# A change to a kernel

A Trainium2 kernel in Tile. Each change is traced through the code before it is run; then its result is given, and at the end why.

## The inputs

From the reference program:

~~~python
D_MODEL = 1024
BATCH = 1
SEQ = 512
DEPTH = 2
N_A = DEPTH // 2
N_B = DEPTH - N_A
HEAD_DIM = 64
MIX_WIDTH = D_MODEL
MEM_HEADS = 4
MEM_WIDTH = MEM_HEADS * HEAD_DIM
MEM_LEN = 256
CONV_CH = MIX_WIDTH - MEM_WIDTH
CONV_K = 3
NSA_HEADS = CONV_CH // HEAD_DIM
NSA_KV_GROUPS = 2
NSA_HPG = NSA_HEADS // NSA_KV_GROUPS
N_BRANCH = 3
NSA_Q_WIDTH = NSA_HEADS * HEAD_DIM
NSA_GATE_WIDTH = NSA_HEADS * N_BRANCH
CMP_LEN = 32
CMP_STRIDE = 16
CMP_HIDDEN = 256
SEL_BLOCK = 64
SEL_TOPK = 16
N_LOCAL_SEL = 2
WINDOW = 512
Q_BLOCK = 128
REL_BUCKETS = 32
REL_MAX_DIST = 1024
FF_DIM = 4 * D_MODEL
EPS = 1e-6
NEG = -1e30
FORCE_SCORE = 1e4
N_MIXERS = 2
N_MLA_LAYERS = (DEPTH + 1) // 2
N_DIFF_LAYERS = DEPTH // 2
MLA_NOPE = 128
MLA_ROPE = 64
MLA_V = 128
MLA_HEADS = D_MODEL // MLA_V
MLA_Q_LORA = 384
MLA_KV_LORA = 256
MLA_ROPE_THETA = 10000.0
DIFF_HEAD_DIM = 64
DIFF_HEADS = D_MODEL // (2 * DIFF_HEAD_DIM)
DIFF_ROT_DIM = DIFF_HEAD_DIM // 4
ROPE_THETA = 500000.0
D_FF = 4 * D_MODEL
def setup_inputs(seed=0):
    out = dict(first_inputs(seed))
    for name, value in second_inputs(seed + 1).items():
        if name != "x":
            out[name + "_2"] = value
    return out
def setup_inputs(seed=0):
    import zlib
    import numpy as np
    out = dict(_drawn_inputs(seed))
    spreads = {}
    factors = {'b_q_gain': 7.32,
     'kv_norm': 2.912,
     'k_gain': 7.903,
     'cmp_pos': 3.498,
     'mem_norm': 7.072,
     'mem_q_gain': 8.0,
     'mem_k_gain': 8.0,
     'mla_q_norm_2': 8.0,
     'mla_kv_norm_2': 8.0,
     'diff_lambda_q1_2': 3.583,
     'diff_lambda_q2_2': 8.0,
     'diff_lambda_k2_2': 8.0,
     'diff_subln_2': 21.617}
    for name, (base, spread) in spreads.items():
        noise = np.random.default_rng([zlib.crc32(name.encode()), seed]).standard_normal(out[name].shape)
        drawn = base * np.exp(spread * noise) if base else spread * noise
        out[name] = __import__('jax').numpy.asarray(drawn.astype(out[name].dtype))
    for name, factor in factors.items():
        out[name] = (out[name] * factor).astype(out[name].dtype)
    return out
~~~

## The kernel

This version passes the check below. Parts that the changes do not touch are left out, as marked.

~~~python
import math
from contextlib import ExitStack
import numpy as np
import concourse.bass as bass
import concourse.tile as tile
from concourse import mybir
from concourse._compat import with_exitstack
FT = mybir.dt.float32
FR = mybir.dt.float32r
I32 = mybir.dt.int32
AF = mybir.ActivationFunctionType
OP = mybir.AluOpType
# ... lines 13 to 17 left out
D = 1024
# ... lines 19 to 24 left out
MT = 4
@with_exitstack
def model_kernel(ctx: ExitStack, tc: tile.TileContext, I, out, tap=lambda *a: None, stop=0):
    nc = tc.nc
    cst = ctx.enter_context(tc.tile_pool(name="cst", bufs=1))
    strm = ctx.enter_context(tc.tile_pool(name="strm", bufs=3))
    prs = ctx.enter_context(tc.tile_pool(name="prs", bufs=6))
    big = ctx.enter_context(tc.tile_pool(name="big", bufs=6))
    wrk = ctx.enter_context(tc.tile_pool(name="wrk", bufs=5))
    sml = ctx.enter_context(tc.tile_pool(name="sml", bufs=22))
    psp = ctx.enter_context(tc.tile_pool(name="psp", bufs=3, space=PSUM))
# ... lines 36 to 39 left out
        return wrk.tile([P, 1024], FT, name=name, tag="w4")
# ... lines 41 to 49 left out
        return psp.tile([P, 512], FT, name=name, tag=tag, bufs=2)
# ... lines 51 to 58 left out
    def bankF(name="pf"):
        return bank("F", name)
    def bankB(name="po"):
        return bank("O", name)
    def bankST(name="pp"):
        return bankS(name + "s"), bankT(name + "t")
# ... lines 65 to 71 left out
    def split(h, l, src, scale=None):
        if scale is None:
# ... lines 74 to 80 left out
    nc.gpsimd.affine_select(ident, ident, pattern=[[1, P]], base=0, channel_multiplier=-1,
# ... lines 82 to 85 left out
    nc.gpsimd.memset(ndiv, -1.0 / D)
    x = cst.tile([P, MT, D], FT, name="x")
    def r16(name, dtype=FR):
        return big.tile([P, 4096], dtype, name=name, tag="r16")
    def new_xT(name="xT"):
        return tuple(r16(name + c).rearrange("p (k n) -> p k n", k=8) for c in "hl")
    def bcast_row(src, off, n, name="gb"):
        t = wrk.tile([P, 1024], FT, name=name, tag="gb", bufs=2)
# ... lines 94 to 103 left out
        raw = strm.tile([P, 1024], FT, name="raw", tag="raw")
# ... lines 105 to 111 left out
    def wload(segs, ncols, gain=None):
        raw = wraw(segs)
        h, l = pair("w")
        gains = gain or [None]
        n = ncols // len(gains)
        for a, g in enumerate(gains):
            c = slice(a * n, (a + 1) * n)
            split(h[:, c], l[:, c], raw[:, c], g)
        return h, l
    def wcols(src, ld, k, c0, n, base=0):
        return wload([(0, (n,), dram(src, base + k * P * ld + c0, [[ld, P], [1, n]]))], n)
    def wblk(src, ld, k0, nk, c0, n, base=0):
        h, l = wload([(0, (nk, n), dram(src, base + k0 * P * ld + c0, [[ld, P], [P * ld, nk], [1, n]]))], nk * n)
        return (h[:, :nk * n].rearrange("p (k n) -> p k n", k=nk),
                l[:, :nk * n].rearrange("p (k n) -> p k n", k=nk))
    def wblk_segs(src, ld, k0, nk, c0, n, base=0):
        return [(0, (nk, n), dram(src, base + k0 * P * ld + c0, [[ld, P], [P * ld, nk], [1, n]]))]
    def dense_a(nK, lhs, weights, chunks, evac, tail=4, ntok=MT, late=None, ahead=3, hook=None):
        nch = len(chunks)
        dst = {}
        def alloc(t):
            if t in dst:
                return
            if nch == 2:
                if t == 0:
                    rot["S"] = rot["T"] = 0
                dst[t] = list(bankST("acc")) if t < 3 else [bankB("acc"), bankB("acc")]
            else:
                dst[t] = [bankT("acc") if t % 2 else bankS("acc")]
        W = {}
        def step(k, t, cs=range(nch)):
            alloc(t)
            wh, wl = W[k]
            lh, ll = lhs(k, t)
            for a, b, st, sp in ((lh, wh, k == 0, False), (lh, wl, False, False), (ll, wh, False, k == nK - 1)):
                for c in cs:
                    c0, c1 = chunks[c]
                    mm(dst[t][c][:, :c1 - c0], a, b[:, c0:c1], st, sp)
        head = max(0, nK - tail)
        k0 = 0
        if late is not None:
            k0 = min(ahead, nK)
            for k in range(k0):
                W[k] = weights(k)
            for t in range(ntok):
                if t == 2:
                    late()
                for k in range(k0):
                    step(k, t)
        for k in range(k0, head):
            W[k] = weights(k)
            for t in range(ntok):
                step(k, t)
        k0 = max(k0, head)
        for k in range(k0, nK):
            W[k] = weights(k)
        if hook:
            hook()
        for t in range(ntok):
            if nch == 2 and t == ntok - 1:
                for c in range(2):
                    for k in range(k0, nK):
                        step(k, t, (c,))
            else:
# ... lines 176 to 182 stand in the diff
                for k in range(nK):
                    w, xx = its[k // 4][p // 2], (xh, xl, xh)[p]
                    for m in range(2):
                        i = mm(ps[m][:, a:b], w[:, k % 4, m * P:(m + 1) * P], xx[:, k, a:b],
                               p == 0 and k == 0, p == 2 and k == nK - 1)
                        if p == 0 and k == 0:
                            firsts.append(i)
            return firsts
        def part(ps, its, a, b, after):
            firsts = []
            for m in range(2):
                for k in range(nK):
                    wh, wl = its[k // 4]
                    ch = wh[:, k % 4, m * P:(m + 1) * P]
                    cl = wl[:, k % 4, m * P:(m + 1) * P]
                    i = mm(ps[m][:, a:b], ch, xh[:, k, a:b], k == 0 and a == 0, False)
                    if k == 0:
                        if after:
                            order(i, after[m])
                        firsts.append(i)
                    mm(ps[m][:, a:b], ch, xl[:, k, a:b], False, False)
                    mm(ps[m][:, a:b], cl, xh[:, k, a:b], False, k == nK - 1)
            return firsts
        W = dict(pre or {})
        def load(u):
            if u < nU and u not in W:
                W[u] = [weights(u, k0) for k0 in range(0, nK, 4)]
        st = []
# ... lines 211 to 224 stand in the diff
                load(2)
            yield ps
        for u in range(2, nU):
            load(u)
            ps = bankST("pu")
            part(ps, W[u], 0, 512, None)
            if early:
                load(u + 1)
# ... lines 233 to 239 stand in the diff
            ks_ = slice(4 * a, 4 * a + 4)
            split(xT[0][:, ks_, ts_], xT[1][:, ks_, ts_], ps.rearrange("p (k n) -> p k n", k=4))
    def rms_rstd(src, n=D, eps=1e-6):
        sq = w4("sq")
        ss = small(1, "ss")
        nc.scalar.activation(sq[:, :n], src, AF.Square, accum_out=ss)
        return rstd_of(ss, 1, n, eps)
    def rms_norm(src, gb):
        r = rms_rstd(src)
        xn = w4("xn")
        if gb is None:
            nc.vector.tensor_scalar(xn, src, r, None, op0=OP.mult)
        else:
            nc.vector.scalar_tensor_tensor(xn, src, r, gb, op0=OP.mult, op1=OP.mult)
        return xn
    def next_xT(norm):
        box = {}
        def after(t, ps):
            if t == 0:
                box["xT"] = new_xT()
            if t > 0:
                to_xT(box["xT"], t - 1, box["src"])
            src = box["src"] = norm(t, ps)
            if t == MT - 1:
                box["late"] = lambda: to_xT(box["xT"], t, src, True)
        return after, box
    def add_res(t, ps):
        for c in range(2):
            nc.vector.tensor_add(x[:, t, c * 512:(c + 1) * 512], x[:, t, c * 512:(c + 1) * 512], ps[c])
    def layer_norm(t, ps, gb, bb, alpha=ALPHA, dst=None):
        xt = x[:, t, :]
        st = small(4, "ln")
        for c in range(2):
            xc = x[:, t, c * 512:(c + 1) * 512]
            nc.vector.scalar_tensor_tensor(xc, xc, alpha, ps[c], op0=OP.mult, op1=OP.add, accum_out=st[:, c:c + 1])
        nmu = st[:, 2:3]
        nc.vector.scalar_tensor_tensor(nmu, st[:, 0:1], st[:, 1:2], ndiv, op0=OP.add, op1=OP.mult)
        sq = w4("sq")
        nc.scalar.activation(sq, xt, AF.Square, bias=nmu, accum_out=st[:, 3:4])
        xg = w4("xg")
        nc.vector.scalar_tensor_tensor(xg, xt, nmu, gb, op0=OP.add, op1=OP.mult)
        r = rstd_of(st[:, 3:4], 1, D, 1e-5)
        for c in (slice(0, 512), slice(512, D)) if dst is not None else (slice(0, D),):
            nc.vector.scalar_tensor_tensor(xt[:, c], xg[:, c], r, bb[:, c], op0=OP.mult, op1=OP.add)
            if dst is not None:
                nc.sync.dma_start(dst[:, c], xt[:, c])
    def head_norm(dst, src, nh, eps=1e-6, np_=P):
        sq = w4("hsq")[:np_]
        nc.scalar.activation(sq[:, :nh * 64], src, AF.Square)
        ss = small(nh, "hss")[:np_]
        nc.vector.reduce_sum(ss, sq[:, :nh * 64].rearrange("p (h d) -> p h d", d=64), axis=AX.X)
        r = rstd_of(ss, nh, 64, eps)
        nc.vector.tensor_tensor(dst.rearrange("p (h d) -> p h d", d=64),
                                src.rearrange("p (h d) -> p h d", d=64),
                                r[:, :, None].to_broadcast([np_, nh, 64]), op=OP.mult)
    def dup_heads(src):
        d = w4("dup").rearrange("p (t h r d) -> p t h r d", t=MT, h=2, r=2)
        for r in range(2):
            nc.gpsimd.tensor_scalar(d[:, :, :, r, :], src.rearrange("p t (h d) -> p t h d", h=2), 1.0, 1.0,
                                    op0=OP.mult, op1=OP.mult)
        return d
    def dup_T(T, d):
# ... lines 302 to 306 left out
    def params():
# ... lines 308 to 310 left out
        for keys, src, cnt, dup in ((("mkg0", "mkg1"), "mem_k_gain", 2, 2), (("mqg0", "mqg1"), "mem_q_gain", 2, 2),
# ... lines 312 to 315 left out
            off = D if src == "mix_norm" else 0
# ... lines 317 to 319 left out
            for a, key in enumerate(keys):
                r0[key] = n + a
            n += cnt
        gps = bankB("gps")
# ... lines 324 to 341 left out
    def pipeline(units, lags, extras=None, fills=None, started=0, post=None):
# ... lines 343 to 345 left out
        for s in range(min(list(extras) + [0]), end):
            for e in extras.get(s, ()):
                e()
            for i, lag in enumerate(lags):
# ... lines 350 to 420 left out
    def mem_norms():
        gb = bcast_row(I["mem_norm"], 0, D)
# ... lines 423 to 426 left out
    def mem_kv(L, mT):
# ... lines 428 to 430 left out
        its = {}
        def weights(k):
            if k % 2 == 0:
                its[k // 2] = wblk(I["mem_w_kv"], 512, k, 2, 0, 512, base=L * D * 512)
# ... lines 435 to 437 left out
        def evac(t, ps):
            head_norm(kn[:, t, :256], ps[0][:, :256], 4)
            split(v[:, t, :, 0, :], v[:, t, :, 1, :], ps[0][:, 256:].rearrange("p (h d) -> p h d", h=4))
        dense_a(8, lambda k, t: (mT[0][:, k, t * P:(t + 1) * P], mT[1][:, k, t * P:(t + 1) * P]),
                weights, [(0, 512)], evac, ntok=2)
        def finish():
            T = bankB("mkT").rearrange("p (a n) -> p a n", a=2)
# ... lines 445 to 448 left out
            stack(kv[:, :, 0, :], kv[:, :, 1, :], T, f"mkg{L}")
            return ks, v
        return finish
    def mem_attention(L, qm, ks, v, oT):
        qs = []
        for a in range(2):
            T = bankB("mqT"), bankB("mqT")
            dup_T(T, dup_heads(qm[:, :, a * P:(a + 1) * P]))
            h, l = pair("mq")
            h, l = (v.rearrange("p (b n) -> p b n", b=2) for v in (h, l))
            for b in range(2):
                split(h[:, b, :], l[:, b, :], T[b], gcol(f"mqg{L}"))
            qs.append((h, l))
        units = []
        for i in range(0, MT, 2):
            for a in range(2):
                st = {}
                def first(i=i, a=a, st=st):
# ... lines 467 to 469 left out
                    for b in range(2):
                        sp = bankS("ms").rearrange("p (i n) -> p i n", i=2)
                        prev = None
                        for d in range(2):
                            qc = slice((i + d) * P, (i + d + 1) * P)
                            m1 = mm(sp[:, d, :], qh[:, b, qc], ks[:, 2 * a + b, :], d == 0, False)
                            if prev is not None:
# ... lines 477 to 487 left out
                def second(i=i, a=a, st=st):
# ... lines 489 to 498 left out
                    for b in range(2):
                        ob = bankB("mo")[:, :256]
# ... lines 501 to 505 left out
    def xT_lhs(xT):
        return lambda k, t: (xT[0][:, k, t * P:(t + 1) * P], xT[1][:, k, t * P:(t + 1) * P])
    def wrounds(src, ld, c0, n, key=None):
        its = {}
        nk = 1024 // n
        def weights(k):
# ... lines 512 to 519 left out
        return weights
    def mem_q(xT, weights, hook=None):
        qm = w4("qm").rearrange("p (t n) -> p t n", t=MT)
        dense_a(8, xT_lhs(xT), weights, [(0, 256)], tail=8,
                evac=lambda t, ps: head_norm(qm[:, t, :], ps[0], 4), hook=hook)
        return qm
    C2 = [(0, 512), (512, 1024)]
    def w_out(src, base, oT, after, ks=range(8)):
        lhs = xT_lhs(oT)
        dense_a(len(ks), lambda k, t: lhs(ks[k], t), lambda k: wcols(src, D, ks[k], 0, D, base=base), C2, after)
    def w_out_part(src, base, oT, ks, alpha=None):
        lhs = xT_lhs(oT)
        todo = []
        W = {}
        def load(c, k):
            if c < 2 and (c, k) not in W:
                h, l = wblk(src, D, k, 2, c * 512, 512, base=base)
                for a in range(2):
                    W[c, k + a] = h[:, a, :], l[:, a, :]
        for c in range(2):
            for t in range(MT):
                def unit(c=c, t=t):
# ... lines 542 to 546 left out
                    ps = bankF("wo")
                    for k in ks:
                        (xh, xl), (wh, wl) = lhs(k, t), W[c, k]
                        mm(ps, xh, wh, k == ks[0], False)
                        mm(ps, xh, wl, False, False)
                        mm(ps, xl, wh, False, k == ks[-1])
                    xc = x[:, t, c * 512:(c + 1) * 512]
                    if alpha is None:
# ... lines 555 to 559 left out
    def seven(buf, k0, src, base, first, alpha):
        a11, a12, a21, a22 = (buf[:, 4 * k:4 * k + 4, 256 * t:256 * t + 256] for t, k in ((0, 0), (0, 1), (1, 0), (1, 1)))
        slots = [r16("rw", FT).rearrange("p (s k n) -> p s k n", s=4, k=2) for _ in range(2)]
# ... lines 563 to 566 left out
        def load(b, kh, nh):
            for i in range(2):
                nc.sync.dma_start(b[i], dram(src, base + (k0 + 4 * kh + 2 * i) * P * D + nh * 512,
                                             [[D, P], [P * D, 2], [1, 512]]))
        def minus(dst, a, b):
            for i in range(2):
                nc.vector.tensor_sub(dst[i], a[i], b[i])
        def parts(v, k, name):
            h, l = pair(name)
            h, l = (c.rearrange("p (k n) -> p k n", k=k) for c in (h, l))
            split(h, l, v)
            return h, l
        def product(key, b, a, op, fresh, rows, cols):
            o = {}
            def operands():
                if op:
                    op()
                o["a"] = parts(st[a] if isinstance(a, str) else a, 4, "sa")
                o["b"] = [parts(v, 2, "sb") for v in b]
            def products():
                if fresh:
                    bank[key] = [(bankF if key == "A" else bankB)("s" + key) for _ in range(2)]
                ps = bank[key]
                ah, al = o["a"]
                for k in range(4):
                    bh, bl = (v[:, k % 2, :] for v in o["b"][k // 2])
                    for n, (p, q) in enumerate(((ah, bh), (ah, bl), (al, bh))):
                        for t in range(2):
                            mm(ps[t], p[:, k, t * P:(t + 1) * P], q, fresh and k == 0 and n == 0, k == 3 and n == 2)
            def evacuation():
                for t in range(2):
                    xc = x[:, 2 * rows + t, cols * 512:cols * 512 + 512]
                    if first and alpha is not None and (rows, cols) not in seen:
                        nc.vector.scalar_tensor_tensor(xc, xc, alpha, bank[key][t], op0=OP.mult, op1=OP.add)
                    else:
                        nc.vector.tensor_add(xc, xc, bank[key][t])
                seen.add((rows, cols))
            return operands, products, evacuation
        def quarter(name="sq"):
            return w4(name).rearrange("p (k n) -> p k n", k=4)
        def op5():
            minus(b11, b12, b11)
            st["s"] = quarter()
            nc.vector.tensor_add(st["s"], a21, a22)
            load(b21, 1, 0)
        def op6():
            minus(b11, b22, b11)
            nc.vector.tensor_sub(st["s"], st["s"], a11)
        def op3():
            nc.vector.tensor_sub(st["s"], a12, st["s"])
        def op7():
            minus(b12, b22, b12)
            st["s3"] = quarter()
            nc.vector.tensor_sub(st["s3"], a11, a21)
        def loads():
            load(b11, 0, 0)
            load(b12, 0, 1)
        return loads, [product("A", b11, a11, lambda: load(b22, 1, 1), True, 0, 0),
                       product("B", b11, "s", op5, True, 1, 1),
                       product("A", b11, "s", op6, False, 0, 1),
                       product("B", b22, "s", op3, False, 0, 1),
                       product("A", b12, "s3", op7, False, 1, 1),
                       product("B", b21, a12, None, True, 0, 0),
                       product("A", b21, a22, lambda: minus(b21, b21, b11), False, 1, 0)]
    def mlp(L, box, w_up, w_down, after, hook=None, tail=3, alpha=None):
# ... lines 632 to 638 stand in the diff
        r2 = None
        for u in range(16):
            if u % 4 == 0:
                if u:
                    loads, todo = seven(r2, 2 * u - 8, w_down, wd, u == 4, alpha)
                    loads()
                r2 = r16("r2", FT).rearrange("p (k n) -> p k n", k=8)
            ps = next(ups)
            rr = w4("rr").rearrange("p (a n) -> p a n", a=2)
            for m in range(2):
                nc.scalar.activation(rr[:, m, :], ps[m], AF.Relu)
                nc.vector.scalar_tensor_tensor(r2[:, (2 * u) % 8 + m, :], ps[m], 0.0, rr[:, m, :],
                                               op0=OP.max, op1=OP.mult)
            for _ in range(2 if u % 4 < 3 else 1):
                if todo:
                    operands, products, evacuation = todo.pop(0)
                    operands()
                    for e in last:
                        e()
                    products()
                    last[:] = [evacuation]
        for e in last:
            e()
        rot["on"] = True
        rs = {}
        def lhs(k, t):
            if k not in rs:
                if hook:
                    h, l = pair("r")
                    h, l = (v.rearrange("p (a n) -> p a n", a=2) for v in (h, l))
                else:
                    if k == 0:
                        rs["t"] = new_xT("r")
                    h, l = (v[:, k:k + 2, :] for v in rs["t"])
                split(h, l, r2[:, k:k + 2, :])
                rs[k], rs[k + 1] = (h[:, 0], l[:, 0]), (h[:, 1], l[:, 1])
            return rs[k][0][:, t * P:(t + 1) * P], rs[k][1][:, t * P:(t + 1) * P]
        dense_a(8, lhs, lambda k: wcols(w_down, D, 24 + k, 0, D, base=wd), C2, after, tail=tail, hook=hook)
    rope_tab = {}
    def rotary():
        rt = w4("rt")
        posi, posf, invf = rt[:, 480:484].bitcast(I32), rt[:, 484:488], rt[:, 488:528]
        nc.sync.dma_start(posi, dram(I["positions_2"], 0, [[1, P], [P, MT]]))
        nc.sync.dma_start(invf, dram(I["invf"], 0, [[0, P], [1, 40]]))
        nc.vector.tensor_copy(posf, posi)
        ang, kk, sn = (rt[:, a * 160:(a + 1) * 160] for a in range(3))
        ang3 = ang.rearrange("p (t f) -> p t f", t=MT)
        nc.vector.tensor_tensor(ang3, posf[:, :, None].to_broadcast([P, MT, 40]),
                                invf[:, None, :].to_broadcast([P, MT, 40]), op=OP.mult)
        nc.vector.tensor_scalar(kk, ang, 1.0 / TWO_PI, MAGIC, op0=OP.mult, op1=OP.add)
        nc.vector.tensor_scalar(kk, kk, MAGIC, None, op0=OP.subtract)
        c1 = 6.28125
        c2 = 0.0019350051879882812
        c3 = TWO_PI - c1 - c2
        for c in (c1, c2, c3):
            nc.vector.scalar_tensor_tensor(ang, kk, -c, ang, op0=OP.mult, op1=OP.add)
        lim = 3.1415925
        nc.vector.tensor_scalar(ang, ang, lim, -lim, op0=OP.min, op1=OP.max)
        nc.scalar.activation(sn, ang, AF.Sin)
        nc.vector.scalar_tensor_tensor(kk, ang, -1.0, ang, op0=OP.mult, op1=OP.max)
        nc.vector.tensor_scalar(kk, kk, -1.0, math.pi / 2, op0=OP.mult, op1=OP.add)
        nc.scalar.activation(kk, kk, AF.Sin)
# ... lines 701 to 725 left out
    def a_segs(u, k0):
        return wblk_segs(I["a_w_in"], 2560, k0, 4, (768, 1536, 0)[u % 3] + u // 3 * 256, 256)
    def halves(t):
        return t[0].rearrange("p (k n) -> p k n", k=4), t[1].rearrange("p (k n) -> p k n", k=4)
    for t in range(2):
        nc.sync.dma_start(x[:, t, :], I["x"][0, t * P:(t + 1) * P, :])
        if t == 0:
            gb = bcast_row(I["mix_norm"], 0, D)
    raws = [wraw(a_segs(0, k0)) for k0 in (0, 4)]
# ... lines 735 to 744 left out
    nc.scalar.dma_start(oh[0:33, :1248], I["onehot"])
    nc.gpsimd.memset(cbias, NEG)
    xT = new_xT()
    xl, rs0 = [], []
    def norm_in(t, n):
        r = rs0[t]
        xn = w4("xn")
        for c in range(n):
            cs = slice(c * (D // n), (c + 1) * (D // n))
            nc.vector.scalar_tensor_tensor(xn[:, cs], x[:, t, cs], r, gb[:, cs], op0=OP.mult, op1=OP.mult)
        xl.append(xn)
    def cut_in(t, pss, low):
        ts_ = slice(t * P, (t + 1) * P)
        for a, ps in enumerate(pss):
            ks_ = slice(4 * a, 4 * a + 4)
            src = ps.rearrange("p (k n) -> p k n", k=4)
            if low:
                nc.vector.tensor_sub(xT[1][:, ks_, ts_], src, xT[0][:, ks_, ts_].bitcast(FT))
            else:
                last = nc.scalar.activation(xT[0][:, ks_, ts_], src, AF.Copy)
        return None if low else last
    def turn_in(t):
        pss = bankST("xt")
        for a, ps in enumerate(pss):
            for k in range(4):
                c0 = (4 * a + k) * P
                i = nc.tensor.transpose(ps[:, k * P:(k + 1) * P], xl[t][:, c0:c0 + P], ident)
        return pss, i
    rs0.append(rms_rstd(x[:, 0, :]))
    norm_in(0, 2)
    rs0.append(rms_rstd(x[:, 1, :]))
    gps = bankB("gr"), bankB("gr"), bankF("gr")
    cols = (0, 512), (512, 1024), (1024, 1248)
    for ps, (c0, c1) in zip(gps, cols):
        mm(ps[0:NH, :c1 - c0], tab, oh[0:33, c0:c1], True, True)
    t0, i0 = turn_in(0)
    i1 = cut_in(0, t0, False)
    order(nc.scalar.activation(prw[0][0], raws[0], AF.Copy), i1)
    norm_in(1, 2)
    t1, i1 = turn_in(1)
    cut_in(0, t0, True)
    i2 = cut_in(1, t1, False)
    cut_in(1, t1, True)
    order(nc.scalar.activation(prw[1][0], raws[1], AF.Copy), i2)
    for n in range(2):
        i3 = nc.vector.tensor_sub(prw[n][1], raws[n], prw[n][0].bitcast(FT))
    for ps, (c0, c1) in zip(gps, cols):
        order(nc.scalar.activation(gs[:, c0:c1], ps[0:NH, :c1 - c0], AF.Copy), i2)
    nc.scalar.activation(prw[2][0], raws[2], AF.Copy)
    for t in range(2, MT):
        rs0.append(rms_rstd(x[:, t, :]))
    nc.vector.tensor_sub(prw[2][1], raws[2], prw[2][0].bitcast(FT))
    norm_in(2, 1)
    split(*prw[3], wraw(a_segs(1, 4)))
    norm_in(3, 1)
    def tables():
        pc = bankB("cb")
        for m in range(31):
            o = 640 + 16 * (30 - m)
            nc.tensor.transpose(pc[:, m * NH:(m + 1) * NH], gs[:, o:o + P], ident[0:NH, 0:NH])
        nc.vector.tensor_copy(cbias[:, :, 0:31].rearrange("p h m -> p m h"),
                              pc[:, :31 * NH].rearrange("p (m h) -> p m h", h=NH))
    pre = {u: [halves(prw[2 * u + a]) for a in range(2)] for u in range(2)}
# ... lines 808 to 814 stand in the diff
            m0["m"] = mem_norms()
        if n == 1:
            mT = r16("mT").rearrange("p (s k n) -> p s k n", s=2, k=8)
            m0["T"] = mT[:, 0], mT[:, 1]
            for t in range(2):
                to_xT(m0["T"], t, m0["m"][t])
            m0["q"] = mem_q(xT, wrounds(I["a_w_in"], 2560, 2304, 256))
        if n == 2:
            m0["kv"] = mem_kv(0, m0["T"])
        if n == 3:
            m0["u"] = mem_attention(0, m0["q"], *m0["kv"](), oT)
            m0["u"][0][0]()
        if 4 <= n <= 6:
            m0["u"][n - 3][0]()
            m0["u"][n - 4][1]()
        if n == 6:
            m0["kv1"] = mem_kv(1, m0["T"])
        if n == 7:
            m0["u"][3][1]()
            m0["kv1"] = m0["kv1"]()
            tables()
    for j in range(3):
        pc = next(zu)
        if j == 0:
            params()
        cs = w4("cs").rearrange("p (a n) -> p a n", a=2)
        for m in range(2):
            nc.scalar.activation(cs[:, m, :], pc[m], AF.Copy)
        side(3 * j)
        pu = next(zu)
        for m in range(2):
            nc.vector.tensor_tensor(cs[:, m, :], pu[m], cs[:, m, :], op=OP.mult)
        yv = w4("yv").rearrange("p (a n) -> p a n", a=2)
        for m in range(2):
            k = 2 * j + m
            nc.vector.tensor_scalar(yv[:, m, :], cs[:, m, :], gcol("conv", 12 + k), None, op0=OP.mult)
            nc.vector.scalar_tensor_tensor(yv[:, m, 1:], cs[:, m, :S - 1], gcol("conv", 6 + k), yv[:, m, 1:],
                                           op0=OP.mult, op1=OP.add)
            nc.vector.scalar_tensor_tensor(yv[:, m, 2:], cs[:, m, :S - 2], gcol("conv", k), yv[:, m, 2:],
                                           op0=OP.mult, op1=OP.add)
        side(3 * j + 1)
        pb = next(zu)
        for m in range(2):
            nc.vector.tensor_tensor(yv[:, m, :], pb[m], yv[:, m, :], op=OP.mult)
        split(oT[0][:, 2 * j:2 * j + 2, :], oT[1][:, 2 * j:2 * j + 2, :], yv)
        side(3 * j + 2)
    nc.sync.dma_start(gd, gs[:, :640])
    tap("oT0h", oT[0].bitcast(FT))
    tap("oT0l", oT[1].bitcast(FT))
    gb = bcast_row(I["mlp_norm"], 0, D)
    def res_norm(gb):
        def norm(t, ps):
            add_res(t, ps)
            return rms_norm(x[:, t, :], gb)
        return norm
    after, box = next_xT(res_norm(gb))
    w_out(I["w_out"], 0, oT, after)
    tap("x0", x)
    after, box2 = next_xT(res_norm(None))
    cw = []
    def load_cw():
        cw.extend(r16("cw" + c).rearrange("p (k n) -> p k n", n=256) for c in "hl")
        for k in range(0, 16, 4):
            raw = strm.tile([P, 1024], FT, name="raw", tag="raw").rearrange("p (k n) -> p k n", k=4)
            nc.sync.dma_start(raw, dram(I["cmp_w1"], k * P * 256, [[256, P], [P * 256, 4], [1, 256]]))
            split(cw[0][:, k:k + 4, :], cw[1][:, k:k + 4, :], raw)
    mlp(0, box, I["w_up"], I["w_down"], after, load_cw)
# ... lines 882 to 884 left out
    xT = box2["xT"]
# ... lines 886 to 892 left out
    def evac_kv(c0, b):
        def evac(t, ps):
            if c0:
                nc.scalar.activation(kvt[:, t, 0:256], ps[0][:, :256], AF.Copy)
            head_norm(kvt[:, t, 256 + b * P:256 + (b + 1) * P], ps[0][:, c0:c0 + P], 2)
# ... lines 898 to 900 left out
    def evac_q2(t, ps):
        head_norm(qt[:, t, 512:768], ps[0][:, 0:256], 4)
# ... lines 903 to 905 left out
    def stack_keys(b):
        T = bankB("kT"), bankB("kT")
# ... lines 908 to 910 left out
    def compress(b):
# ... lines 912 to 917 left out
        uT = bankB("uT"), bankB("uT")
# ... lines 919 to 931 left out
        hp = bankB("hid")[:, :256]
        for k in range(16):
            if b == 0:
                w1h, w1l = (c[:, k, :] for c in cw)
            else:
                if k % 4 == 0:
                    w1 = wblk(I["cmp_w1"], 256, k, 4, 0, 256, base=2048 * 256)
# ... lines 939 to 952 left out
        T = bankB("hT")
        for a in range(2):
            nc.tensor.transpose(T[:, a * 64:(a + 1) * 64], u2[:, a * P:(a + 1) * P], ident[:64, :64])
        op = bankB("cp")
        if b == 0:
# ... lines 958 to 961 left out
            head_norm(kc[:, 0:64], op[:64, :64], 1, np_=64)
            nc.vector.tensor_copy(kc[:, 64:128], kc[:, 0:64])
            yield
            T = bankB("kcT")
            nc.tensor.transpose(T[:, :64], kc, ident[:64, :64])
            split(kcs[:, 0, :], kcs[:, 1, :], T[:, :64], gcol("kg0"))
        else:
# ... lines 969 to 972 left out
            for g in range(2):
                for a in range(2):
                    i = mm(op[:, g * 64:(g + 1) * 64], ht[:, a * 2 + g, :, :].rearrange("p r c -> p (r c)"),
                           w2[:, a, :], g == 0 and a == 0, a == 1)
                    if prev is not None:
# ... lines 978 to 986 left out
    c0_, c1_ = compress(0), compress(1)
# ... lines 988 to 992 left out
    for n_, u in enumerate((4, 5, 0, 1, 2, 3)):
        g = u // 3
        pu = {}
        def prep1(u=u, g=g, pu=pu, n_=n_):
# ... lines 997 to 1000 left out
            for t in range(MT):
                nc.tensor.transpose(T[:, t * P:(t + 1) * P], qt[:, t, u * P:(u + 1) * P], ident)
# ... lines 1003 to 1010 left out
        def prep2(u=u, g=g, pu=pu):
            sc = bankB("sc")
            prev = None
            for j in range(2):
                for ir in range(MT):
# ... lines 1016 to 1018 left out
                    m1 = mm(o, q, kcs[:, 0, g * 32:(g + 1) * 32], prev is None, False)
                    if prev is not None:
# ... lines 1021 to 1029 left out
            nc.vector.tensor_reduce(mx, z8, axis=AX.X, op=OP.max)
            nc.vector.tensor_scalar(mx, mx, -1e29, None, op0=OP.max)
            nc.vector.tensor_tensor(z8, z8, mx[:, :, None].to_broadcast([P, 8, 32]), op=OP.subtract)
            nc.scalar.activation(z[:, :256], z[:, :256], AF.Exp)
            nc.vector.reduce_sum(sm, z8, axis=AX.X)
            nc.vector.tensor_scalar(sm, sm, 1e-30, None, op0=OP.max)
            nc.vector.reciprocal(sm, sm)
            gv = gates[:, 3, 6 * u:6 * u + 1]
            nc.vector.tensor_tensor(sm.rearrange("p (j i) -> p j i", j=2), sm.rearrange("p (j i) -> p j i", j=2),
                                    bass.AP(tensor=gv.tensor, offset=gv.offset, ap=[list(gv.ap[0]), [3, 2], [-36, 4]]),
                                    op=OP.mult)
            nc.gpsimd.tensor_tensor(z[:, 256:512].rearrange("p (i j c) -> p i j c", i=4, j=2),
                                    z4.rearrange("p j i c -> p i j c"),
                                    sm.rearrange("p (j i) -> p i j", j=2)[:, :, :, None].to_broadcast([P, 4, 2, 32]),
                                    op=OP.mult)
            pu["z"] = z
        def prep3(u=u, pu=pu):
            z = pu["z"]
            T = bankT("cT")
            for i in range(MT):
                o = 256 + (3 - i) * 64
                nc.tensor.transpose(T[0:64, i * P:(i + 1) * P], z[:, o:o + 64], ident)
            pc = pu["pc"]
            nc.scalar.activation(pc[0:64, :], T[0:64, :], AF.Copy)
            nc.vector.tensor_sub(pc[64:128, :], T[0:64, :], pc[0:64, :].bitcast(FT))
        at(8 * n_ - (5 if n_ == 0 else 5), prep1)
        at(8 * n_ - (3 if n_ == 0 else 3), prep2)
        at(8 * n_ - 1, prep3)
        for j in range(2):
            for half in range(2):
                pts = {}
                for b in range(2):
                    st = {}
                    def first(u=u, g=g, j=j, half=half, b=b, st=st, pu=pu):
                        def scores(o, i):
                            nn = o.shape[-1]
                            for s in range(2):
                                mm(o, pu["q"][:, j, i * P:(i + 1) * P], kd[:, b, g, s, :nn], s == 0, s == 1)
                        z, rc = soft_half(half, scores, lambda i: falling(pu["strip"][:, j, :nkeys(i)]), 1.0)
                        hcol = (2 * u + j) * 3 + 1 + b
                        scale_half(half, z, rc, [gates[:, 2 * half + a, hcol:hcol + 1] for a in range(2)])
                        st["z"] = z
                    def turned(half=half, st=st):
                        st["pt"] = probs_T(half, st["z"])
                    def second(u=u, g=g, j=j, half=half, b=b, st=st, pu=pu, pts=pts):
                        pt = st["pt"]
                        if b == 0:
                            pts["o"] = bankB("no")[:, :256]
                        ob = pts["o"]
                        av_stack(ob, lambda kt: vv[:, kt, b, g].rearrange("p s d -> p (s d)"), pt, 2 * half + 2,
                                 first=b == 0, last=False)
                        if b == 1:
                            c0 = half * 256
                            mm(ob, vcs[:, g, j].rearrange("p s d -> p (s d)"), pu["pc"][:, c0:c0 + 256], False, True)
                            p0 = slice(j * 64, j * 64 + 64)
                            unstack(*(o[p0, u, c0:c0 + 256].rearrange("p (t n) -> p t n", t=2) for o in oT),
                                    ob.rearrange("p (t n) -> p t n", t=2),
                                    qt[p0, 2 * half:2 * half + 2, u * P:(u + 1) * P])
                    units.append((first, turned, second))
    rnd = [wrounds(I["w_kv_shared"], 768, 0, 512, "kvn"), wrounds(I["w_kv_shared"], 768, 512, 256, "kvn"),
           wrounds(I["b_w_in"], 1060, 804, 256, "mixn"), wrounds(I["b_w_in"], 1060, 512, 292, "mixn"),
           *(wrounds(I["b_w_in"], 1060, c * 256, 256, "mixn") for c in range(2))]
    def rnd_pre(n, ks=(0, 2)):
# ... lines 1093 to 1101 stand in the diff
    qt = qtv[:, :MT * 768].rearrange("p (t n) -> p t n", t=MT)
# ... lines 1103 to 1123 stand in the diff
    tap("vcs", vcs.bitcast(FT))
    tap("cbias", cbias)
    mu = []
    at(1, lambda: mu.extend(mem_attention(1, qm, *m0["kv1"], oT)))
    for n in range(4):
        at(2 * n + 3, lambda n=n: mu[n][0]())
        at(3 * n + 5, lambda n=n: mu[n][1]())
    fills = {}
    for n, e in enumerate(w_out_part(I["w_out"], D * D, oT, (4, 5, 6, 7))):
        fills[18 + 4 * n] = [e]
    at(50, lambda: rot.update(on=False))
    pipeline(units, (0, 2, 3), extras, fills, 1)
    rot["on"] = True
    tap("oT1h", oT[0].bitcast(FT))
    tap("oT1l", oT[1].bitcast(FT))
    after, box = next_xT(res_norm(bcast_row(I["mlp_norm"], D, D)))
    w_out(I["w_out"], D * D, oT, after, range(4))
    tap("x2", x)
    def norm(t, ps):
        add_res(t, ps)
        return x[:, t, :]
    after, box2 = next_xT(norm)
    mlp(1, box, I["w_up"], I["w_down"], after)
    xT = box2["xT"]
    tap("x3", x)
    if stop == 2:
        return
    rotary()
    def ln_rows(kind, L):
        return (bcast_row(I[f"ln_{kind}_g_2"], L * D, D), bcast_row(I[f"ln_{kind}_b_2"], L * D, D))
    def ln_next(rows_, alpha=ALPHA):
        def norm(t, ps):
            layer_norm(t, ps, *rows_, alpha)
            return x[:, t, :]
        return next_xT(norm)
    cmask = cst.tile([P, NH * 56], FT, name="cmask", tag="bias")[:, :512]
    nc.gpsimd.memset(cmask, 0.0)
    nc.gpsimd.affine_select(cmask[:, 384:], cmask[:, 384:], pattern=[[-1, P]], base=0, channel_multiplier=1,
                            compare_op=OP.is_ge, fill=NEG)
    g_lat = bcast_row(I["mla_q_norm_2"], 0, 384)
    nc.sync.dma_start(g_lat[:, 384:640], dram(I["mla_kv_norm_2"], 0, [[0, P], [1, 256]]))
    cT = tuple(r16("cT" + c) for c in "hl")
    cTv = tuple(c[:, :2560].rearrange("p (k n) -> p k n", k=5) for c in cT)
    kps = cT[0][:, 2560:3584].rearrange("p (s n) -> p s n", s=2)
    def lat_w(k):
        return wload([(0, (384,), dram(I["mla_w_dq_2"], k * P * 384, [[384, P], [1, 384]])),
                      (384, (320,), dram(I["mla_w_dkv_2"], k * P * 320, [[320, P], [1, 320]]))], 704)
    def lat_evac(t, ps):
        c = w4("lat")
        sq = w4("lsq")
        r = []
        for a, (src, n) in enumerate(((ps[0], 384), (ps[1][:, :256], 256))):
            ss = small(1, "lss")
            nc.scalar.activation(sq[:, a * 384:a * 384 + n], src, AF.Square, accum_out=ss)
            r.append(rstd_of(ss, 1, n, 1e-6))
        nc.vector.scalar_tensor_tensor(c[:, 0:384], ps[0], r[0], g_lat[:, 0:384], op0=OP.mult, op1=OP.mult)
        nc.vector.scalar_tensor_tensor(c[:, 384:640], ps[1][:, :256], r[1], g_lat[:, 384:640], op0=OP.mult, op1=OP.mult)
        rope(c[:, 640:704][:, None, :], ps[1][:, 256:320][:, None, :], t, 1, 32, "mla")
        latp.append((t, c))
        if t > 0:
            lat_T(*latp.pop(0))
        if t == MT - 1:
            lat_T(*latp.pop(0))
    latp = []
    def lat_T(t, c):
        Ta, Tb = bankST("latT")
# ... lines 1190 to 1198 left out
    dense_a(8, xT_lhs(xT), lat_w, [(0, 384), (384, 704)], lat_evac, late=box2["late"])
# ... lines 1200 to 1205 left out
    def rope_q(g4):
# ... lines 1207 to 1212 left out
        dense_a(3, lambda k, t: tuple(c[:, k, t * P:(t + 1) * P] for c in cTv),
                lambda k: tuple(w[:, k * 256:(k + 1) * 256] for w in wr), [(0, 256)], evac)
        qr4[g4] = qr
    for hp in range(4):
        gp = {}
        def values(hp=hp, gp=gp):
# ... lines 1219 to 1223 left out
            dense_a(2, lambda k, t: tuple(c[:, 3 + k, t * P:(t + 1) * P] for c in cTv),
# ... lines 1225 to 1236 left out
        for hh in range(2):
            h = 2 * hp + hh
            ph = {}
            def head(h=h, ph=ph):
# ... lines 1241 to 1243 left out
                ps = bankST("qk")
                for m, ks_ in ((0, (0, 1, 2)), (1, (3, 4))):
                    for n_, k in enumerate(ks_):
# ... lines 1247 to 1255 left out
            for half in range(2):
# ... lines 1257 to 1272 left out
                def second(h=h, hh=hh, half=half, st=st, gp=gp):
                    pt = st["pt"]
                    ob = bankB("lo")[:, :256]
# ... lines 1276 to 1282 left out
    for n, e in enumerate(w_out_part(I["mla_w_o_2"], 0, oT, range(4), ALPHA)):
# ... lines 1284 to 1288 left out
    after, box = ln_next(ln_rows("mix", 0), 1.0)
    w_out(I["mla_w_o_2"], 0, oT, after, range(4, 8))
    tap("x4", x)
    after, box2 = ln_next(ln_rows("ffn", 0), 1.0)
    mlp(0, box, I["ffn_w_up_2"], I["ffn_w_down_2"], after, alpha=ALPHA)
    xT = box2["xT"]
# ... lines 1295 to 1298 left out
    for a, key in enumerate(("q1", "k1", "q2", "k2")):
# ... lines 1300 to 1312 left out
    def diff_w(n, half):
        if n < 12 and (n, half) not in dw:
            dw[n, half] = wblk(I["diff_w_qkv_2"], 3072, 4 * half, 4, n % 3 * D + n // 3 * 256, 256)
    def diff_round(r, bank):
# ... lines 1317 to 1320 left out
        for part in range(3):
            for t in range(MT):
                def unit(part=part, t=t):
# ... lines 1324 to 1333 left out
                    for k in range(8):
                        wh, wl = (w[:, k % 4, :] for w in dw[n, k // 4])
                        mm(ps, xT[0][:, k, ts_], wh, k == 0, False)
                        mm(ps, xT[0][:, k, ts_], wl, False, False)
                        mm(ps, xT[1][:, k, ts_], wh, False, k == 7)
# ... lines 1339 to 1356 left out
    for n in (0, 1, 2, 4, 5, 6, 3, 7, 8, 9, 10, 11):
        if n == 3:
            box2["late"]()
# ... lines 1360 to 1364 left out
    for r in range(1, 4):
        def fill(r=r, n=0):
            if n == 0:
                rounds.append(diff_round(r, lambda t: bankF("df")))
# ... lines 1369 to 1372 left out
    for n, e in enumerate(w_out_part(I["diff_w_o_2"], 0, oT, range(4), ALPHA)):
        fills.setdefault(10 + n, []).append(e)
    pend = []
    for h in range(8):
        ph = {}
        def head(h=h, ph=ph):
            qk, ph["v"], _ = rounds[h // 2]
            hc = slice(h % 2 * P, (h % 2 + 1) * P)
            T = bankST("dqT")
# ... lines 1382 to 1385 left out
            T = bankB("dkT")
# ... lines 1387 to 1391 left out
        for half in range(2):
# ... lines 1393 to 1411 left out
            def second(h=h, half=half, st=st, ph=ph):
                pt = st["pt"]
                ob = bankB("do")
# ... lines 1415 to 1439 left out
    after, box = ln_next(ln_rows("mix", 1), 1.0)
# ... lines 1441 to 1445 left out
    mlp(1, box, I["ffn_w_up_2"], I["ffn_w_down_2"], after, tail=4, alpha=ALPHA)
# ... lines 1447 to 1462 left out
_INS = ['x', 'mem', 'mix_norm', 'a_w_in', 'a_conv_w', 'b_w_in', 'b_q_gain', 'kv_norm', 'w_kv_shared', 'k_gain',
        'cmp_pos', 'cmp_w1', 'cmp_w2', 'rel_bias', 'mem_norm', 'mem_w_kv', 'mem_q_gain', 'mem_k_gain', 'w_out',
        'mlp_norm', 'w_up', 'w_down', 'positions_2', 'ln_mix_g_2', 'ln_mix_b_2', 'mla_w_dq_2', 'mla_q_norm_2',
# ... lines 1466 to 1468 left out
def kernel(**inputs):
# ... lines 1470 to 1475 left out
    arrays, I = {}, {}
    for name, a in data.items():
        arrays[f"in_{name}_dram"] = a
        I[name] = nc.dram_tensor(f"in_{name}_dram", a.shape, mybir.dt.from_np(a.dtype), kind="ExternalInput").ap()
    out = nc.dram_tensor("out_0_dram", (1, S, D), FT, kind="ExternalOutput").ap()
# ... lines 1481 to 1484 left out
~~~

## The check

Each version is built for the chip and then run in the instruction-level simulator with its race detector on. The run must end, and the outputs must be finite and agree with the reference within bounds. A version can fail by a data race, a semaphore race, a deadlock, NaN or inf, wrong values, a read of memory that it has not written, or a refusal by the build. The simulator fills memory that was never written with NaN and refuses most reads of bytes that still belong to an earlier tile. Tile gives a tile its slot at its first write; tiles of one tag take their slots in the order in which the code first writes them, while other ready work may be reordered; a deadlock over slots is found when the kernel is built.

## Change 1, to the kernel above

~~~diff
--- before.py
+++ after.py
@@ -176,7 +176,7 @@
                 for k in range(k0, nK):
                     step(k, t)
             evac(t, [dst[t][c][:, :c1 - c0] for c, (c0, c1) in enumerate(chunks)])
-    def dense_b(xh, xl, nK, nU, weights, late, early, pre=None, early_late=False):
+    def dense_b(xh, xl, nK, nU, weights, late, early, pre=None, early_late=None):
         def part_first(ps, its, a, b):
             firsts = []
             for p in range(3):
@@ -211,14 +211,13 @@
         for u in range(2):
             load(u)
             if u == 1 and early_late:
-                late()
+                early_late()
             ps = bankST("pu")
             if pre and u in pre:
                 st.append((ps, part_first(ps, W[u], 0, 256)))
             else:
                 st.append((ps, part(ps, W[u], 0, 256, None)))
-        if not early_late:
-            late()
+        late()
         for u, (ps, f) in enumerate(st):
             part(ps, W[u], 256, 512, f)
             if u == 1 and early:
@@ -233,7 +232,9 @@
             yield ps
     def to_xT(xT, t, src, late=False):
         ts_ = slice(t * P, (t + 1) * P)
-        for a, ps in enumerate((bankB("xt"), bankB("xt")) if late else bankST("xt")):
+        if late is True:
+            late = (bankB, bankB)
+        for a, ps in enumerate([b("xt") for b in late] if late else bankST("xt")):
             for k in range(4):
                 c0 = (4 * a + k) * P
                 nc.tensor.transpose(ps[:, k * P:(k + 1) * P], src[:, c0:c0 + P], ident)
@@ -632,7 +633,7 @@
         xT = box["xT"]
         wd = L * 4096 * D
         ups = dense_b(xT[0], xT[1], 8, 16,
-                      lambda u, k0: wblk(w_up, 4096, k0, 4, u * 256, 256, base=L * D * 4096), box["late"], True, early_late=True)
+                      lambda u, k0: wblk(w_up, 4096, k0, 4, u * 256, 256, base=L * D * 4096), lambda: None, True, early_late=box["late"])
         rot["on"] = False
         todo = []
         last = []
@@ -808,7 +809,8 @@
     oT = new_xT("oT")
     zu = dense_b(xT[0], xT[1], 8, 9,
                  lambda u, k0: wblk(I["a_w_in"], 2560, k0, 4, (768, 1536, 0)[u % 3] + u // 3 * 256, 256),
-                 lambda: [to_xT(xT, t, xl[t], True) for t in (2, 3)], True, pre)
+                 lambda: to_xT(xT, 3, xl[3], (bankB, bankB)), True, pre,
+                 lambda: to_xT(xT, 2, xl[2], (bankF, bankF)))
     m0 = {}
     def side(n):
         if n == 0:
@@ -1093,9 +1095,9 @@
         return lambda: [rnd[n](k) for k in ks]
     dense_a(8, xT_lhs(xT), rnd[0], [(0, 512)], evac_kv(256, 0), late=box2["late"], ahead=4, hook=rnd_pre(1))
     dense_a(8, xT_lhs(xT), rnd[1], [(0, 256)], evac_kv(0, 1), tail=8, hook=rnd_pre(2))
-    qm = mem_q(xT, rnd[2], rnd_pre(3, (0, 3)))
     next(c0_)
     next(c1_)
+    qm = mem_q(xT, rnd[2], rnd_pre(3, (0, 3)))
     next(c0_)
     kd = r16("kd").rearrange("p (b g s n) -> p b g s n", b=2, g=2, s=2)
     qtv = r16("qt", FT)
@@ -1103,21 +1105,21 @@
     gates = qtv[:, 3072:3216].rearrange("p (t n) -> p t n", t=MT)
     stack_keys(0)
     dense_a(8, xT_lhs(xT), rnd[3], [(0, 292)], evac_q2)
-    next(c0_)
     next(c1_)
-    rnd_pre(4, (0, 4))()
     for e in extras.pop(-5):
         e()
-    dense_a(8, xT_lhs(xT), rnd[4], [(0, 256)], lambda t, ps: head_norm(qt[:, t, 0:256], ps[0], 4))
+    next(c0_)
+    rnd_pre(4, (0, 4))()
+    next(c1_)
     next(c0_)
     next(c1_)
     units[0][0]()
     stack_keys(1)
-    rnd_pre(5, (0, 4))()
+    dense_a(8, xT_lhs(xT), rnd[4], [(0, 256)], lambda t, ps: head_norm(qt[:, t, 0:256], ps[0], 4))
     for e in extras.pop(-3):
         e()
+    rnd_pre(5, (0, 4))()
     dense_a(8, xT_lhs(xT), rnd[5], [(0, 256)], lambda t, ps: head_norm(qt[:, t, 256:512], ps[0], 4))
-    next(c1_)
     oT = new_xT("oT")
     tap("qt", qt)
     tap("gates", gates)
~~~

### Trace

1. Diff, in order.
 - `dense_b`: `early_late` becomes a callable, run at `u == 1` before that round's `bankST("pu")`. `late()` always runs after both first rounds.
 - `to_xT`: `late` may be a pair of bank functions, and `True` maps to `(bankB, bankB)`.
 - `mlp`: `late` becomes an empty lambda and `early_late=box["late"]`.
 - `zu`: token block 2 turns through `(bankF, bankF)` between rounds 0 and 1. Block 3 turns through `(bankB, bankB)` after round 1.
 - `mem_q` moves behind the first `next(c0_)` and `next(c1_)`.
 - The later `compress` steps, `rnd_pre(4)`, `rnd_pre(5)`, `stack_keys(1)` and the rounds `rnd[4]`, `rnd[5]` are reordered. Tags touched include PSUM S, T, F, O and the weight pairs.

2. `mlp`. Does the late block still land before its readers? At u=1, `early_late()` calls `to_xT(box["xT"], t, src, True)`, the same call at the same place as before. `late()` is now empty there. `True` becomes two `bankB` calls, as before. `box["late"]` exists because `after` sets it at `t == MT - 1`, in the dense call before `mlp`. This hunk keeps its old meaning.

3. `to_xT` names. `[b("xt") for b in late]` yields two tiles, and with `late=False` the `bankST` arm still runs. Each tile takes four transposes of 128 columns, 512 fp32 in all, which is one 2 KiB bank. The tiles are read by `split`, as for the other banks. The operands are legal whichever tag the bank carries.

4. Data order in `zu`. Are columns 256:512 of `xT` written before they are read? `part_first(ps, W[u], 0, 256)` reads only blocks 0 and 1, written by `cut_in`. Block 2 (256:384) is written at u=1 and block 3 (384:512) by `late()`. The loop `part(ps, W[u], 256, 512, f)` follows both. `xl[2]` and `xl[3]` come from `norm_in(2, 1)` and `norm_in(3, 1)`, earlier in the code. The names `xT` and `xl` still mean the first tiles at the first `next(zu)`. No unwritten read arises here.

5. Slots of tag F. The line `return psp.tile([P, 512], FT, name=name, tag=tag, bufs=2)` gives two slots per tag, and `bankF` is `bank("F", name)`. The bodies of `bankS` and `bankT` are left out, so what they do must come from their users. In `dense_a` with `nch == 2` and `nK` 8, `dst[t] = list(bankST("acc")) if t < 3 else [bankB("acc"), bankB("acc")]`, and all four t accumulate over the first k before the first `evac`. Eight banks are live together, and the Trainium skill's PSUM page gives eight 2 KiB banks per partition. S, T and O with two slots each make six, so the third `bankST` must sit in the two F slots. `rot["S"] = rot["T"] = 0` before t=0 fits a rotation of three: two calls on S/T and one on F.

6. Is that rotation active in the first `next(zu)`? The printed `rot["on"] = False` stands in `mlp`, after `dense_b` is called. The first `w_out` precedes it and already needs three `bankST` pairs live. No printed line switches rotation on before that `w_out`, so it is on from the start unless a left-out line says otherwise.

7. Count the `bankST` calls. `turn_in(0)` is call 0, `turn_in(1)` call 1, `pu` of u=0 call 2, `pu` of u=1 call 3. If the counter starts at 0 and the third call goes to F, as the reset in `dense_a` suggests, then `pu` of u=0 takes F and F. `bankF("gr")` held one F slot before that; `order(nc.scalar.activation(gs[:, c0:c1], ...), i2)` reads it earlier in the code, so it frees and both halves of `pu` 0 get their slots.

8. With that, are two more F tiles obtainable at u=1? Tile xt a=0 needs an F slot at its first transpose, and both are held by `pu` 0. `pu` 0 is released only after its last reader, the `AF.Copy` into `cs` after `pc = next(zu)`. Before that come the matmuls of `part(ps, W[u], 256, 512, f)`, which read `xh[:, k, 256:512]`. Columns 256:384 of that are written by the `split` out of the very xt tiles that wait. The cycle is xt slot → `pu` 0 release → columns 256:384 → xt. No reordering of ready work opens it, because every edge is data or slot.

9. Before the change the same turn used `bankB` with only `gr` in O, and `gr` is released by independent copies. So the O pair had no such loop; the move to F creates it. If the hidden counter put F at call 0 or call 1, `pu` 0 would sit in S/T and the turn would only wait for `gr` or an `xt` tile that frees by itself. The phase is therefore the one thing the printed lines do not fix; the reset points to the third call.

10. `compress` reorder. Are the generator steps still enough? `c0_` gets four `next` calls before and after, and so does `c1_`. `prep1` (-5) reads `qt` columns 512:640 from `evac_q2`, which precedes it. `prep2` (-3) reads `kcs` and `gates`; the fourth `next(c0_)` and `evac_q2` stand before it. `units[0][0]` reads `pu["q"]` and `kd[:, 0]`, both earlier. These reads are closed.

11. Weight pairs held across steps. `rnd_pre(4, (0, 4))` now loads two pairs, and two `c1_` steps, one `c0_` step, a unit's first part and `stack_keys(1)` run before `rnd[4]` reads them. Pool `prs` has six bufs. Whether those `compress` steps need two pairs at once lies in left-out lines. The old code already held `rnd_pre(3, (0, 3))` over three `compress` steps, so it stays only a lesser doubt.

12. Weighing. The data order, the generator counts and the `mlp` hunk close. The strongest suspicion is the F slots at the first `next(zu)`: if the third `bankST` call lands on F, the cycle is certain on every schedule and the build should find it. The pair pool is a weaker second candidate of the same kind. The forecast is a slot deadlock at build, with the hidden rotation phase as the main reason it might yet pass.

Verdict before the run: it deadlocks (chance of passing: 36 in 100).

### Result

The version deadlocked.

~~~text
DeadlockException: Deadlock detected!
Tile cmask_10911 (needed by I-10912, InstMemset from kernel.py::1162) is waiting for a slot of tag 'bias' of pool 'cst' (bufs=1); all of that tag's slots are held by cbias_106.
Tile xt_252 (needed by I-254, InstMatmult from kernel.py::240) is waiting for a slot of tag 'F' of pool 'psp' (bufs=2); all of that tag's slots are held by pus_202, put_203.
Tile wh_524 (needed by I-526, InstActivation from kernel.py::74) is waiting for a slot of tag 'wh' (without tag= or offset=, a tile's tag is its name) of pool 'prs' (bufs=6); all of that tag's slots are held by wh_100, wh_102, wh_104, wh_473, wh_479, wh_98.
Tile raw_726 (needed by I-727, InstDMACopy from kernel.py::110) is waiting for a slot of tag 'raw' (without tag= or offset=, a tile's tag is its name) of pool 'strm' (bufs=3); all of that tag's slots are held by raw_522, raw_528, raw_720.
Tile strip_5322 (needed by I-5323, InstDMACopy from kernel.py::1010) is waiting for a slot of tag 'gb' of pool 'wrk' (bufs=2); all of that tag's slots are held by gb_1652, gb_399.
If the tiles on a line above must be live at the same time, raise bufs= for their tag or give some of them another tag.
  line 1483, in kernel: with tile.TileContext(nc) as tc:
~~~

## Why change 1 failed

Another version passed the same check. Against the failing version:

~~~diff
--- before.py
+++ after.py
@@ -232,9 +232,7 @@
             yield ps
     def to_xT(xT, t, src, late=False):
         ts_ = slice(t * P, (t + 1) * P)
-        if late is True:
-            late = (bankB, bankB)
-        for a, ps in enumerate([b("xt") for b in late] if late else bankST("xt")):
+        for a, ps in enumerate((bankB("xt"), bankB("xt")) if late else bankST("xt")):
             for k in range(4):
                 c0 = (4 * a + k) * P
                 nc.tensor.transpose(ps[:, k * P:(k + 1) * P], src[:, c0:c0 + P], ident)
@@ -809,8 +807,8 @@
     oT = new_xT("oT")
     zu = dense_b(xT[0], xT[1], 8, 9,
                  lambda u, k0: wblk(I["a_w_in"], 2560, k0, 4, (768, 1536, 0)[u % 3] + u // 3 * 256, 256),
-                 lambda: to_xT(xT, 3, xl[3], (bankB, bankB)), True, pre,
-                 lambda: to_xT(xT, 2, xl[2], (bankF, bankF)))
+                 lambda: to_xT(xT, 3, xl[3], True), True, pre,
+                 lambda: to_xT(xT, 2, xl[2]))
     m0 = {}
     def side(n):
         if n == 0:
~~~

The message reports that `xt_252`, needed by the transpose I-254, waits for a slot of tag 'F' in pool `psp` (bufs=2), and both slots are held by `pus_202` and `put_203`. These two names come from `bankST("pu")`, which appends "s" and "t". The pair is that of u=0, since the turn runs at `u == 1` before that round's own `bankST("pu")`.

The change sends block 2 through `lambda: to_xT(xT, 2, xl[2], (bankF, bankF))`. Those tiles need the F slots. The `pu` pair frees them only after its last reader, the `AF.Copy` into `cs`. That copy needs `part(ps, W[u], 256, 512, f)`, which reads columns 256:512 of `xT`, and 256:384 are written by the split out of the waiting `xt` tiles. The rule is slot reuse under bufs=2: the counts come from the code and the holders from the message. The 'bias', 'wh', 'raw' and 'gb' lines are likely work stalled behind this.

In the repair, `lambda: to_xT(xT, 2, xl[2])` is the curing line: the turn takes its banks through `bankST` in rotation, so it no longer asks for the two slots that `pu` holds. `to_xT(xT, 3, xl[3], True)` still means two `bankB` tiles. This removes the cycle rather than silencing the check.

On a chip. The build stops while the instructions are being ordered, so no program exists and nothing reaches a chip.

The trace in hindsight. The forecast was right, by the right cause. Step 8 decided it: xt slot, release of `pu` 0, columns 256:384, xt. Steps 5 to 7 rested on the left-out bodies of `bankS` and `bankT` and inferred that the third pair sits in F; the message confirms it, with `pus_202` and `put_203` in F, so the phase doubted in step 9 is settled. 

Step 11 named a lesser doubt over weight pairs. The passing version keeps that reordering, so it causes no deadlock there; the 'wh' line in the message has holders from the early kernel and likely follows from the stall. Step 10's orders also stand in the passing version.

To carry over. When a change names a PSUM tag directly for a new tile, find which live tiles a rotating allocator has put in that tag's slots, and check whether their release depends on data that the new tile produces.
